# A change to a kernel

A Trainium2 kernel in raw Bass. Each change is traced through the code before it is run; then its result is given, and at the end why.

## The inputs

From the reference program:

~~~python
D_MODEL = 1024
BATCH = 1
SEQ = 256
DEPTH = 2
CHUNK = 64
EPS = 1e-6
HG_HEADS = 4
HG_DK = 128
HG_DV = 128
HG_WIDTH = HG_HEADS * HG_DV
SW_HEADS = 8
KV_HEADS = 2
GROUP = SW_HEADS // KV_HEADS
HEAD_DIM = 64
SW_WIDTH = SW_HEADS * HEAD_DIM
KV_WIDTH = KV_HEADS * HEAD_DIM
WINDOW = 128
W_CHUNKS = WINDOW // CHUNK
IN_WIDTH = 4 * HG_WIDTH + SW_WIDTH + 2 * KV_WIDTH + 2 * D_MODEL
D_FF = 3584
N_EXPERTS = 8
TOP_K = 2
N_DENSE = (DEPTH + 1) // 2
N_MOE = DEPTH // 2
PLE_DIM = 256
kernel_name = "hybrid_hgrn2_swa_moe_trunk"
_drawn_inputs = setup_inputs
def setup_inputs(seed: int = 0) -> dict:
    key = jax.random.key(seed)
    ks = jax.random.split(key, 24)
    f32 = jnp.float32
    def nrm(k, shape, fan_in):
        return jax.random.normal(k, shape, f32) * fan_in ** -0.5
    def gain(k, shape):
        return 1.0 + 0.02 * jax.random.normal(k, shape, f32)
    return {
        "x": jax.random.normal(ks[0], (BATCH, SEQ, D_MODEL), f32),
        "p": jax.random.normal(ks[1], (DEPTH, BATCH, SEQ, PLE_DIM), f32),
        "lb_logits": jax.random.normal(ks[2], (DEPTH, HG_WIDTH), f32),
        "g_mix": gain(ks[3], (DEPTH, D_MODEL)),
        "w_in": nrm(ks[4], (DEPTH, D_MODEL, IN_WIDTH), D_MODEL),
        "q_norm": gain(ks[5], (DEPTH, HEAD_DIM)),
        "k_norm": gain(ks[6], (DEPTH, HEAD_DIM)),
        "sinks": 0.5 * jax.random.normal(ks[7], (DEPTH, SW_HEADS), f32),
        "hgrn_norm": gain(ks[8], (DEPTH, HG_WIDTH)),
        "w_pa": nrm(ks[9], (DEPTH, HG_WIDTH, D_MODEL), HG_WIDTH),
        "w_pb": nrm(ks[10], (DEPTH, SW_WIDTH, D_MODEL), SW_WIDTH),
        "w_o": nrm(ks[11], (DEPTH, D_MODEL, D_MODEL), D_MODEL),
        "g_ffn": gain(ks[12], (DEPTH, D_MODEL)),
        "w_dense_gate": nrm(ks[13], (N_DENSE, D_MODEL, D_FF), D_MODEL),
        "w_dense_up": nrm(ks[14], (N_DENSE, D_MODEL, D_FF), D_MODEL),
        "w_dense_down": nrm(ks[15], (N_DENSE, D_FF, D_MODEL), D_FF),
        "w_router": nrm(ks[16], (N_MOE, D_MODEL, N_EXPERTS), D_MODEL),
        "w_moe_gate": nrm(ks[17], (N_MOE, N_EXPERTS, D_MODEL, D_FF), D_MODEL),
        "w_moe_up": nrm(ks[18], (N_MOE, N_EXPERTS, D_MODEL, D_FF), D_MODEL),
        "w_moe_down": nrm(ks[19], (N_MOE, N_EXPERTS, D_FF, D_MODEL), D_FF),
        "g_ple": gain(ks[20], (DEPTH, D_MODEL)),
        "w_ple_gate": nrm(ks[21], (DEPTH, D_MODEL, D_MODEL), D_MODEL),
        "w_ple_up": nrm(ks[22], (DEPTH, PLE_DIM, D_MODEL), PLE_DIM),
    }
def setup_inputs(seed=0):
    import zlib
    import numpy as np
    out = dict(_drawn_inputs(seed))
    spreads = {}
    factors = {'q_norm': 6.389, 'k_norm': 3.697, 'sinks': 8.0, 'g_ple': 8.0}
    for name, (base, spread) in spreads.items():
        noise = np.random.default_rng([zlib.crc32(name.encode()), seed]).standard_normal(out[name].shape)
        drawn = base * np.exp(spread * noise) if base else spread * noise
        out[name] = __import__('jax').numpy.asarray(drawn.astype(out[name].dtype))
    for name, factor in factors.items():
        out[name] = (out[name] * factor).astype(out[name].dtype)
    return out
~~~

## The kernel

This version passes the check below. Parts that the changes do not touch are left out, as marked.

~~~python
from contextlib import ExitStack
import concourse.bass as bass
from concourse import mybir
ALU = mybir.AluOpType
ACT = mybir.ActivationFunctionType
F32 = mybir.dt.float32
F32R = mybir.dt.float32r
I32 = mybir.dt.int32
U8 = mybir.dt.uint8
AX_X = mybir.AxisListType.X
P = 128
BANK = 512
EPS = 1e-6
CHUNK = 64
# ... lines 15 to 19 left out
TOP_K = 2
RAW_SLOTS = 6
# ... lines 22 to 25 left out
def build_trunk(nc, x_in, p_in, lb_logits, g_mix, w_in, q_norm, k_norm, sinks, hgrn_norm, w_pa, w_pb, w_o,
                g_ffn, w_dense_gate, w_dense_up, w_dense_down, w_router, w_moe_gate, w_moe_up, w_moe_down,
                g_ple, w_ple_gate, w_ple_up, out):
    _, SEQ, D = x_in.shape
# ... lines 30 to 33 left out
    EXPERTS = w_moe_gate.shape[1]
    TILES = SEQ // P
# ... lines 36 to 39 left out
    STEPS = D_FF // BANK
    EXTRA = 3
    ITEMS = EXPERTS + EXTRA + 1
# ... lines 43 to 47 left out
    F, Q, G, QA, KVA, I, GATES = range(7)
# ... lines 49 to 52 left out
    PER_STEP = 2 * KD * BANK // UNIT + BANK // P * D // UNIT
    G_UNITS = KD * BANK // UNIT
    D_UNITS = BANK // P * D // UNIT
    PER_ITEM = STEPS * PER_STEP
# ... lines 57 to 92 left out
    MOE = UP1 + 1
# ... lines 94 to 97 left out
    FIRST_PARTS = [(0, 0, 1), (0, 1, 1), (0, 2, 1), (0, 3, 1), (1, 0, 2), (1, 2, 2)]
# ... lines 99 to 107 left out
    def item_gate(s):
        return 0 if s == 0 else 2 * G_UNITS + (s - 1) * PER_STEP
# ... lines 110 to 113 left out
    with ExitStack() as ctx:
        def sb(name, shape, dt=F32):
            return ctx.enter_context(nc.sbuf_tensor(name, shape, dt))
        def sem(name):
            return ctx.enter_context(nc.semaphore(name))
# ... lines 119 to 126 left out
        arena = sb("arena", [P, 4096 + 3584 + 5120 + 1536 + 1280])
# ... lines 128 to 157 left out
        pick = qk_mem[:, 0:256].rearrange("p (t s) -> p t s", t=TILES)
# ... lines 159 to 162 left out
        column = sb("column", [P, P])
        LEVELS = [16, 8, 4, 2, 1]
        masks = sb("masks", [P, 1 + len(LEVELS), BLOCK], U8)
        int_a = toks[:, 0:P].bitcast(I32)
        int_b = toks[:, P:2 * P].bitcast(I32)
        sw_mask = sb("sw_mask", [P, 2 * P])
        before = sb("before", [P, EXPERTS, EXPERTS])
# ... lines 170 to 179 left out
        CHUNKS = [slice(c * CHUNK, (c + 1) * CHUNK) for c in range(P // CHUNK)]
        minus_half = sb("minus_half", [P, 32])
# ... lines 182 to 197 left out
        pair_a, pair_b = pairs_mem[:, 0], pairs_mem[:, 1]
        rank = sb("rank", [P, TILES, EXPERTS])
        chosen = sb("chosen", [P, TILES, EXPERTS])
        gate_w = sb("gate_w", [P, TILES, EXPERTS])
        top = sb("top", [P, TILES])
        place = sb("place", [P, TILES, EXPERTS])
# ... lines 204 to 212 stand in the diff
        sum_token = sb("sum_token", [P, 1], I32)
# ... lines 214 to 226 stand in the diff
        def last_act(a, part):
            return a[:, 2 * part:2 * part + 2, :].rearrange("p k (t c) -> p k t c", t=TILES)
        def last_act_ps(part):
# ... lines 230 to 234 left out
        first_filled = [sem(f"first{k}_filled") for k in range(UNIT // BANK - 1)]
# ... lines 236 to 246 left out
        vector_step = sem("vector_step")
# ... lines 248 to 256 left out
        gains_loaded = sem("gains_loaded")
        x_gained_ready = sem("x_gained_ready")
        counted = sem("counted")
# ... lines 260 to 265 stand in the diff
        slots_loaded = sem("slots_loaded")
        hT_high = sem("hT_high")
        hT_ready = sem("hT_ready")
# ... lines 269 to 321 left out
        routed = sem("routed")
        picks_ready = sem("picks_ready")
# ... lines 324 to 331 left out
        item_actT = sem("item_actT")
        item_y_done = sem("item_y_done")
# ... lines 334 to 340 stand in the diff
        p_transposed = sem("p_transposed")
        pT_high = sem("pT_high")
# ... lines 343 to 356 left out
        def _(sp):
            for t in range(TILES):
                sp.dma_start(x[:, t, :], x_in[0, t * P:(t + 1) * P, :]).then_inc(x_loaded[t], 16)
            def load_unit(n, source, items=0):
                if n >= RAW_SLOTS:
                    sp.wait_ge(low_ready, n - RAW_SLOTS + 1 + items * PER_ITEM)
                k = source.shape[1]
                dst = raw[:, n % RAW_SLOTS, :].rearrange("p (k n) -> p k n", k=k)
                sp.dma_start(dst, source).then_inc(raw_filled[n % RAW_SLOTS], 16)
# ... lines 366 to 370 left out
            sp.dma_start(sink_row[:, :, :], sinks.unsqueeze(0).to_broadcast([P, DEPTH, SW_HEADS])).then_inc(router_loaded, 16)
# ... lines 372 to 382 left out
            sp.wait_ge(routed, 1)
            count = sp.value_load(n_items_i[0:1, 0:1], min_val=EXPERTS, max_val=EXPERTS + EXTRA)
# ... lines 385 to 398 left out
        def _(pool):
            steps = [0]
            def link(ins):
                steps[0] += 1
                ins.then_inc(pool_step, 1)
                pool.wait_ge(pool_step, steps[0])
# ... lines 405 to 410 left out
            nc.gpsimd.iota(int_b, pattern=[[0, P]], base=0, channel_multiplier=1).then_inc(pool_constants, 1)
            def norm_rstd(n):
                pool.wait_ge(squares_ready, TILES * (n + 1))
                link(nc.gpsimd.tensor_scalar(meansq[:, :], sumsq[:, :], 1.0 / D, EPS, ALU.mult, ALU.add))
                nc.gpsimd.tensor_tensor(rstd[:, :], meansq[:, :], minus_half[:, 0:TILES], ALU.pow).then_inc(rstd_ready, 1)
# ... lines 416 to 419 left out
            def fetch_slots():
                pool.wait_ge(normed_ready, TILES)
                pool.dma_start(x_sum[0:SEQ, :].rearrange("(t p) d -> p t d", p=P), x[:, :, :]).then_inc(sums_stored, 16)
                pool.dma_start(x_sum[SEQ:SEQ + P, :], x[:, 0, :]).then_inc(sums_stored, 16)
                pool.dma_start(x_rows[0:SEQ, :].rearrange("(t p) d -> p t d", p=P), normed[:, :, :]).then_inc(rows_stored, 16)
                pool.dma_start(x_rows[SEQ:SEQ + P, :], normed[:, 0, :]).then_inc(rows_stored, 16)
# ... lines 426 to 456 stand in the diff
                    nc.gpsimd.memset(y_rows, 0.0).then_inc(item_y_ready, 2)
                norm_rstd(3 * layer + 1)
# ... lines 459 to 462 left out
        def _(act_e):
            split = [0]
            def keep_up(used, items=0, end=None):
                while split[0] < (used + SLOTS if end is None else min(used + SLOTS, end)):
                    n = split[0]
                    act_e.wait_ge(raw_filled[n % RAW_SLOTS], 16 * (n // RAW_SLOTS + 1) + items * (16 * PER_ITEM // RAW_SLOTS))
                    if n >= SLOTS:
                        act_e.wait_ge(units_used, n - SLOTS + 1 + items * PER_ITEM)
                    nc.scalar.activation(w_hi[:, n % SLOTS, :], raw[:, n % RAW_SLOTS, :], ACT.Copy).then_inc(high_ready, 1)
                    split[0] += 1
# ... lines 473 to 507 left out
            def mixer(layer):
                base = MIX_AT[layer]
                tasks = len(TASKS) * layer
                def take(c, dst, func, of_heads=False):
# ... lines 512 to 514 left out
                    for t in range(TILES):
# ... lines 516 to 518 left out
                        nc.scalar.activation(dst(t), src, func, scale=rstd[:, t:t + 1]).then_inc(proj_taken, 1)
# ... lines 520 to 625 left out
            def experts():
# ... lines 627 to 643 left out
                count = act_e.value_load(n_items_i[0:1, 0:1], min_val=EXPERTS, max_val=EXPERTS + EXTRA)
                with act_e.Fori(0, count) as t:
# ... lines 646 to 668 left out
                    for half in range(2):
# ... lines 670 to 672 left out
                        else:
                            act_e.wait_ge(units_used, t * PER_ITEM + MOE + PER_ITEM)
# ... lines 675 to 679 left out
            def embedding(layer, items=0):
# ... lines 681 to 693 left out
                else:
                    for piece, (t, half) in enumerate(PIECES):
                        if piece < 3:
                            act_e.wait_ge(out_pieces, 3 * PLE1_OUT + piece + 1)
                        else:
                            act_e.wait_ge(units_used, base + GATE_UNITS + items * PER_ITEM)
# ... lines 700 to 712 left out
            def first_high_part(part):
                n, k, count = FIRST_PARTS[part]
# ... lines 715 to 755 left out
        def _(dve):
            steps = [0]
            def link(ins):
                steps[0] += 1
                ins.then_inc(vector_step, 1)
                dve.wait_ge(vector_step, steps[0])
            split = [0]
            def keep_up(used, items=0, end=None):
                while split[0] < (used + SLOTS if end is None else min(used + SLOTS, end)):
                    n = split[0]
                    dve.wait_ge(high_ready, n + 1 + items * PER_ITEM)
                    nc.vector.tensor_tensor(w_lo[:, n % SLOTS, :], raw[:, n % RAW_SLOTS, :],
                                            w_hi[:, n % SLOTS, :].bitcast(F32), ALU.subtract).then_inc(low_ready, 1)
                    split[0] += 1
            def low(part, full, cols):
                return nc.vector.tensor_tensor(part[1][cols], full, part[0][cols].bitcast(F32), ALU.subtract)
            def first_constants():
                dve.wait_ge(pool_constants, 1)
                nc.vector.tensor_tensor(ident[:, :], int_a, int_b, ALU.is_equal).then_inc(vector_constants, 1)
                dve.wait_ge(params_transposed, 1)
                nc.vector.memset(sw_mask[:, :], 0.0)
                nc.vector.tensor_copy(params[:, 0:PARAM_ROWS], banks(TRB)[:, 0:PARAM_ROWS]).then_inc(params_ready, 1)
                dve.wait_ge(params_ready, 1)
            def bound_exponents():
# ... lines 780 to 783 left out
                nc.vector.tensor_tensor(lb_tmp[:, 2, :], l1, lb_tmp[:, 0, :], ALU.subtract).then_inc(lb_diffs, 1)
            def bounds():
# ... lines 786 to 788 left out
                link(nc.vector.tensor_tensor(lb_tmp[:, 4, :], lb_tmp[:, 1, :], lb_tmp[:, 3, :], ALU.mult))
                link(nc.vector.tensor_tensor(lb_tmp[:, 5, :], lb_tmp[:, 2, :], lb_tmp[:, 3, :], ALU.mult))
                link(nc.vector.tensor_tensor(lb_tmp[:, 5, :], lb_tmp[:, 4, :], lb_tmp[:, 5, :], ALU.add))
                nc.vector.tensor_tensor(lb[:, 0, :], lb_tmp[:, 4, :], lb_tmp[:, 4, :], ALU.subtract)
                link(nc.vector.tensor_tensor(lb[:, 1, :], lb_tmp[:, 5, :], lb_tmp[:, 4, :], ALU.subtract))
                link(nc.vector.tensor_scalar(lb_rest[:, :, :], lb[:, :, :], -1.0, 1.0, ALU.mult, ALU.add))
            def constants():
# ... lines 796 to 807 stand in the diff
                nc.vector.tensor_copy(column[:, :], int_a)
                link(nc.vector.tensor_tensor(later[:, :], int_a, int_b, ALU.is_gt))
                nc.vector.tensor_tensor(add_parts[:, :], ident[0:2 * EXPERTS, 0:EXPERTS], ident[0:2 * EXPERTS, EXPERTS:2 * EXPERTS], ALU.add)
                for own in BLOCKS:
                    nc.vector.tensor_copy(masks[own, 0, :], ident[own, own])
                link(nc.vector.tensor_tensor(int_a, int_a, int_b, ALU.bitwise_xor))
                for own in BLOCKS:
# ... lines 815 to 858 left out
            def weigh(layer, j):
# ... lines 860 to 863 left out
                nc.vector.tensor_tensor(ev[:, :, 1, :], ev[:, :, 1, :], qv[:, :, 1, :], ALU.mult).then_inc(level_ready, 1)
# ... lines 865 to 883 left out
            def head_means(heads, width, squares):
                link(nc.vector.reduce_sum(head_sumsq[:, 0:heads], squares, AX_X))
                nc.vector.tensor_scalar(head_meansq[:, 0:heads], head_sumsq[:, 0:heads], 1.0 / width, EPS,
                                        ALU.mult, ALU.add).then_inc(head_sums, 1)
# ... lines 888 to 898 left out
            def softmax_max(layer, a):
# ... lines 900 to 904 left out
                def own(values):
# ... lines 906 to 912 left out
                nc.vector.tensor_tensor(own(sw_sink), sink, own(sw_max), ALU.subtract).then_inc(sw_max_ready, 1)
            def attention_norm(layer, a):
# ... lines 915 to 921 left out
                nc.vector.tensor_tensor(of_task(qkv[:, t, 0:SW], a, HEAD_DIM),
# ... lines 923 to 925 left out
                                        ALU.mult).then_inc(yb_ready, 1)
            def mixer(layer):
# ... lines 928 to 969 left out
                nc.vector.tensor_scalar(qbT.rearrange("p (b h) t -> p b (h t)", b=2), ps[:, UP:TRB + 1:2, :],
                                        params[:, Q_GAIN + layer:Q_GAIN + layer + 1], HEAD_DIM ** -0.5,
                                        ALU.mult, ALU.mult).then_inc(qkT_ready, 1)
# ... lines 973 to 1020 left out
                def merged_low(g):
                    dve.wait_ge(mergedT_high, 4 * layer + g + 1)
                    low(hT, banks(g).rearrange("p (k t) -> p k t", k=2),
                        (slice(None), slice(2 * g, 2 * g + 2))).then_inc(mergedT_ready, 1)
                for piece, (t, half) in enumerate(PIECES):
# ... lines 1026 to 1033 left out
                    nc.vector.tensor_tensor(branch[:, t, a_cols], branch[:, t, a_cols], branch[:, t, b_cols],
                                            ALU.add).then_inc(merged_ready, 1)
# ... lines 1036 to 1042 left out
            def add_to_x(stage, bank, used, n, gain):
                for piece, (t, half) in enumerate(PIECES):
# ... lines 1045 to 1050 left out
                    nc.vector.tensor_tensor(xv, xv, banks(bank + 2 * t + half), ALU.add).then_inc(x_updated, 1)
            def gain_x(t):
                dve.wait_ge(gains_loaded, 16)
                dve.wait_ge(x_updated, 4 * WO1_OUT + 3 + t)
                nc.vector.tensor_tensor(x_gained[:, t, :], x[:, t, :], gain_rows, ALU.mult).then_inc(x_gained_ready, 1)
            def dense():
                dve.wait_ge(rstd_ready, 2)
                for s in range(STEPS):
                    keep_up(DENSE0 + item_up(s) + G_UNITS - 1)
                    dve.wait_ge(units_used, DENSE0 + item_up(s) + G_UNITS)
                    for t in range(TILES):
                        dve.wait_ge(silu_done, TILES * s + t + 1)
                        nc.vector.scalar_tensor_tensor(act[t], banks(6 + t), rstd[:, t:t + 1], act[t],
                                                       ALU.mult, ALU.mult).then_inc(act_ready, 1)
                    if s < STEPS - 1:
                        keep_up(DENSE0 + (item_down(s - 1) + D_UNITS - 1 if s else item_up(s) + G_UNITS))
                        for t in range(TILES):
                            dve.wait_ge(actT_high, TILES * s + t + 1)
                            low(innerT, banks(6 + t).rearrange("p (k t) -> p k t", k=4),
                                (slice(None), slice(None), slice(t * P, (t + 1) * P))).then_inc(actT_ready, 1)
                for part in range(2):
                    keep_up(DENSE0 + item_down(STEPS - 2) + part)
                    dve.wait_ge(actT_high, TILES * (STEPS - 1) + part + 1)
                    nc.vector.tensor_tensor(last_act(innerT[1], part), last_act_ps(part), last_act(innerT[0], part).bitcast(F32),
                                            ALU.subtract).then_inc(actT_ready, 1)
                keep_up(PLE0 - 2)
                add_to_x(DENSE_OUT, 0, PLE0, 2, PLE_GAIN)
            def route():
                e2 = [P, TILES, EXPERTS, EXPERTS]
                dve.wait_ge(logits_done, 1)
                nc.vector.tensor_copy(logit_parts, banks(GATE)[0:2 * EXPERTS, 0:SEQ]).then_inc(logits_copied, 1)
# ... lines 1082 to 1084 left out
                own = logits[:, :, :].unsqueeze(3).to_broadcast(e2)
                nc.vector.tensor_tensor(pair_a[:, :, :, :], other, own, ALU.is_gt)
                link(nc.vector.tensor_tensor(pair_b[:, :, :, :], other, own, ALU.is_equal))
                link(nc.vector.tensor_tensor(pair_b[:, :, :, :], pair_b[:, :, :, :],
                                             before[:, :, :].unsqueeze(1).to_broadcast(e2), ALU.mult))
                link(nc.vector.tensor_tensor(pair_a[:, :, :, :], pair_a[:, :, :, :], pair_b[:, :, :, :], ALU.add))
                link(nc.vector.reduce_sum(rank[:, :, :], pair_a[:, :, :, :], AX_X))
                nc.vector.tensor_scalar(chosen[:, :, :], rank[:, :, :], TOP_K - 0.5, None, ALU.is_lt).then_inc(chosen_ready, 1)
                gain_x(1)
                dve.wait_ge(places_done, 1)
# ... lines 1095 to 1109 stand in the diff
                link(nc.vector.tensor_tensor(gate_w[:, :, :], gate_w[:, :, :], chosen[:, :, :], ALU.mult))
                link(nc.vector.reduce_sum(top[:, :], gate_w[:, :, :], AX_X))
# ... lines 1112 to 1179 stand in the diff
                        keep_up(MOE + item_up(s) + G_UNITS - (s > 0), t)
                        dve.wait_ge(units_used, t * PER_ITEM + MOE + item_up(s) + G_UNITS)
# ... lines 1182 to 1201 stand in the diff
                        if s == STEPS - 1:
                            actT_low_part(s)
                        if s:
                            keep_up(MOE + item_down(s - 1) + D_UNITS - (s == STEPS - 1), t)
                    keep_up(MOE + PER_ITEM - D_UNITS, t)
                    dve.wait_ge(spread_ready, t + 1)
                    nc.vector.tensor_copy(slot_now[:, :], slot_next[:, :]).then_inc(slot_copied, 1)
                    for half in range(2):
                        dve.wait_ge(gatheredT_high, KD * (t + 1) + 4 * half + 4)
                        low(hT, banks(GATE + half).rearrange("p (k s) -> p k s", k=4),
# ... lines 1212 to 1217 stand in the diff
                        norm_low(5, PLE_GAIN + KD, range(0, 4))
                    dve.wait_ge(item_combined, piece + 1)
                    xv = x[:, tile, half * BANK:(half + 1) * BANK]
                    nc.vector.tensor_tensor(xv, xv, banks(2 * tile + half), ALU.add).then_inc(item_added, 1)
                split[0] -= PER_ITEM
                return count
            def split_p(layer):
                dve.wait_ge(pT_high, layer + 1)
                low(inner, banks(P_BANK[layer]), (slice(None), slice(0, PLE * TILES))).then_inc(pT_ready, 1)
            def embedding(layer, items=0):
# ... lines 1228 to 1237 left out
                for piece, (t, half) in enumerate(PIECES):
# ... lines 1239 to 1251 left out
                    nc.vector.tensor_tensor(x[:, t, cols], x[:, t, cols], ple_gate[:, t, cols], ALU.add).then_inc(x_updated, 1)
            def first_low_part(part):
                n, k, count = FIRST_PARTS[part]
# ... lines 1255 to 1259 left out
                nc.vector.tensor_tensor(w_lo[:, n, cols], raw[:, n, cols], w_hi[:, n, cols].bitcast(F32),
                                        ALU.subtract).then_inc(low_ready if (n, k) in FIRST_ENDS else first_low, 1)
# ... lines 1262 to 1288 left out
        def _(pe):
            def products(o, x_parts, x_cols, n, width, k, cols, first, last, items=0):
# ... lines 1291 to 1293 left out
                elif k == 0 or (n, k) in FIRST_ENDS:
                    pe.wait_ge(low_ready, n + 1 + items * PER_ITEM)
# ... lines 1296 to 1303 left out
            def mm(o, lhsT, rhs, start, stop):
                return nc.tensor.matmul(o, lhsT, rhs, start=start, stop=stop)
# ... lines 1306 to 1593 left out
            def route():
# ... lines 1595 to 1621 left out
                for own in CHUNKS:
                    last = mm(counts[own], ones[:, own], chosen[:, 1, :], False, True)
                last.then_inc(places_done, 1)
            def gather_first():
                pe.wait_ge(picks_ready, 1)
                for k in range(KD):
                    for t in range(TILES):
                        last = mm(banks(GATE, 2)[:, k * P:(k + 1) * P], normed[:, t, k * P:(k + 1) * P], pick[:, t, :],
# ... lines 1630 to 1640 stand in the diff
                   True, True).then_inc(item_combined, 1)
            def flip_summed_x(half):
                pe.wait_ge(item_added, 2 * half + 2)
                flip_half(x, NORM_BANK[2], half, x_transposed)
            def experts():
                route()
                ple_up_tile(1, [(0, 0), (0, 1)])
                pe.wait_ge(normed_ready, TILES)
# ... lines 1649 to 1655 stand in the diff
                    def step_product(first_unit, bank, first=False):
                        for k in range(KD):
                            if first and k % 4 == 0:
                                pe.wait_ge(gatheredT_ready, t * 2 + k // 4 + 1)
                            last = products(banks(bank), hT, columns(k, 0), MOE + first_unit + k // 4, BANK, k % 4,
                                            slice(0, BANK), k == 0, k == KD - 1, t)
# ... lines 1662 to 1672 left out
                    for s in range(STEPS):
                        if s:
                            pe.wait_ge(item_silu, t * STEPS + s)
                        step_product(item_gate(s), GATE, s == 0)
                        if s:
                            flip(s - 1)
# ... lines 1679 to 1687 stand in the diff
                                for half in range(2):
                                    last = down_tile(s - 1, k, half)
                                if k % 2:
# ... lines 1691 to 1710 left out
                pe.wait_ge(spread_ready, count)
                for piece, (t, half) in enumerate(PIECES):
                    pe.wait_ge(item_y_ready, count * 2 + 1 + half)
                    if piece == 3:
                        pe.wait_ge(gatheredT_ready, count * 2 + 2)
# ... lines 1716 to 1744 left out
            count = experts()
# ... lines 1746 to 1765 left out
~~~

## The check

Each version is built for the chip and then run in the instruction-level simulator with its race detector on. The run must end, and the outputs must be finite and agree with the reference within bounds. A version can fail by a data race, a semaphore race, a deadlock, NaN or inf, wrong values, a read of memory that it has not written, or a refusal by the build. The simulator fills memory that was never written with NaN and refuses most reads of bytes that still belong to an earlier tile.

## Change 1, to the kernel above

~~~diff
--- before.py
+++ after.py
@@ -204,9 +204,13 @@
         over = sb("over", [P, EXPERTS])
         over_before = sb("over_before", [P, EXPERTS])
         extra_of = sb("extra_of", [P, EXTRA, EXPERTS])
-        item_place = sb("item_place", [P, TILES, ITEMS])
-        slot_columns = sb("slot_columns", [P, TILES, 1 + ITEMS])
-        item_gate_w = slot_columns[:, :, 0:ITEMS]
+        slot_columns = sb("slot_columns", [P, TILES, 2])
+        slots = sb("slots", [P, ITEMS, 2])
+        entries = sb("entries", [P, TILES, TOP_K, 2])
+        codes = sb("codes", [P, TILES, TOP_K], I32)
+        code_max = sb("code_max", [P, TILES])
+        code_sum = sb("code_sum", [P, TILES])
+        code_base, code_over, code, first_code, first_gate = (pair_b[:, :, n, :] for n in range(5))
         slot_now = sb("slot_now", [P, 3])
         slot_next = sb("slot_next", [P, 3])
         slot_token = sb("slot_token", [P, 1], I32)
@@ -214,13 +218,14 @@
         pad_row = sb("pad_row", [P, 1])
         pad_now = sb("pad_now", [P, 1])
         pool_spare = sb("pool_spare", [P, 1])
-        item_expert = sb("item_expert", [P, ITEMS])
+        extra_expert = sb("extra_expert", [P, EXTRA])
         item_expert_i = sb("item_expert_i", [P, ITEMS], I32)
         n_items = sb("n_items", [P, 1])
         n_items_i = sb("n_items_i", [P, 1], I32)
         ps = ctx.enter_context(nc.psum_tensor("ps", [P, 8, BANK], F32))
         x_rows = nc.dram_tensor("x_rows", [SEQ + P, D], F32)
         x_sum = nc.dram_tensor("x_sum", [SEQ + P, D], F32)
+        slot_rows = nc.dram_tensor("slot_rows", [P * ITEMS, 2], F32)
         GATE, UP, TRA, TRB = 4, 5, 6, 7
         def banks(b, n=1):
             return ps[:, b:b + n, :].rearrange("p b n -> p (b n)")
@@ -260,6 +265,11 @@
         gates_ready = sem("gates_ready")
         rows_stored = sem("rows_stored")
         slots_done = sem("slots_done")
+        pads_written = sem("pads_written")
+        codes_ready = sem("codes_ready")
+        entries_ready = sem("entries_ready")
+        slot_rows_stored = sem("slot_rows_stored")
+        slot_rows_loaded = sem("slot_rows_loaded")
         tokens_ready = sem("tokens_ready")
         spare_written = sem("spare_written")
         slot_copied = sem("slot_copied")
@@ -334,7 +344,6 @@
         item_y_ready = sem("item_y_ready")
         sums_stored = sem("sums_stored")
         sum_token_ready = sem("sum_token_ready")
-        pads_ready = sem("pads_ready")
         x_summed = sem("x_summed")
         item_combined = sem("item_combined")
         item_added = sem("item_added")
@@ -426,31 +435,49 @@
                 pool.wait_ge(rows_stored, 32)
                 pool.wait_ge(sums_stored, 32)
                 nc.gpsimd.memset(pool_spare[:, :], 0.0).then_inc(spare_written, 1)
+                pool.wait_ge(codes_ready, 1)
+                pool.wait_ge(entries_ready, 1)
+                pool.wait_ge(slot_rows_stored, 16)
+                for t in range(TILES):
+                    for n in range(TOP_K):
+                        pool.wait_ge(spare_written, TOP_K * t + n + 1)
+                        nc.gpsimd.tensor_tensor(pool_spare[:, :], minus_half[:, 0:1], minus_half[:, 0:1],
+                                                ALU.add).then_inc(spare_written, 1)
+                        nc.gpsimd.indirect_dma_start(out=slot_rows[:, :], out_offset=bass.IndirectOffsetOnAxis(codes[:, t, n:n + 1], 0),
+                                                     in_=entries[:, t, n, :], in_offset=None).then_inc(slot_rows_stored, 16)
+                pool.wait_ge(slot_rows_stored, 16 + 16 * TILES * TOP_K)
+                pool.wait_ge(spare_written, TILES * TOP_K + 1)
+                nc.gpsimd.tensor_tensor(pool_spare[:, :], minus_half[:, 0:1], minus_half[:, 0:1], ALU.add).then_inc(spare_written, 1)
+                pool.dma_start(slots[:, :, :], slot_rows[:, :].rearrange("(s i) c -> s i c", i=ITEMS)).then_inc(slot_rows_loaded, 16)
+                spares = TILES * TOP_K + 2
                 pool.wait_ge(routed, 1)
                 count = pool.value_load(n_items_i[0:1, 0:1], min_val=EXPERTS, max_val=EXPERTS + EXTRA)
                 with pool.Fori(0, count) as t:
                     pool.wait_ge(item_y_ready, t * 2 + 2)
                     pool.wait_ge(sums_stored, t * 16 + 32)
                     pool.wait_ge(sum_token_ready, t + 1)
-                    pool.wait_ge(spare_written, t * 2 + 1)
+                    pool.wait_ge(spare_written, t * 2 + spares)
                     nc.gpsimd.tensor_tensor(pool_spare[:, :], minus_half[:, 0:1], minus_half[:, 0:1],
                                             ALU.add).then_inc(spare_written, 1)
                     nc.gpsimd.indirect_dma_start(out=x_sum[:, :], out_offset=bass.IndirectOffsetOnAxis(sum_token[:, 0:1], 0),
                                                  in_=y_rows, in_offset=None, compute_op=ALU.add).then_inc(sums_stored, 16)
                     pool.wait_ge(tokens_ready, t + 1)
-                    pool.wait_ge(spare_written, t * 2 + 2)
+                    pool.wait_ge(spare_written, t * 2 + spares + 1)
                     nc.gpsimd.tensor_tensor(pool_spare[:, :], minus_half[:, 0:1], minus_half[:, 0:1],
                                             ALU.add).then_inc(spare_written, 1)
                     nc.gpsimd.indirect_dma_start(out=x_slots, out_offset=None, in_=x_rows[:, :],
                                                  in_offset=bass.IndirectOffsetOnAxis(slot_token[:, 0:1], 0)).then_inc(slots_loaded, 16)
                 pool.wait_ge(sums_stored, count * 16 + 32)
-                pool.wait_ge(spare_written, count * 2 + 1)
+                pool.wait_ge(spare_written, count * 2 + spares)
                 nc.gpsimd.tensor_tensor(pool_spare[:, :], minus_half[:, 0:1], minus_half[:, 0:1], ALU.add).then_inc(spare_written, 1)
                 pool.dma_start(x[:, :, :], x_sum[0:SEQ, :].rearrange("(t p) d -> p t d", p=P)).then_inc(x_summed, 16)
             for layer in range(DEPTH):
                 norm_rstd(3 * layer)
                 heads_rstd(2 * layer, TILES * (SW_HEADS + KV_HEADS))
                 heads_rstd(2 * layer + 1, TILES * HEADS)
+                if layer == 0:
+                    pool.wait_ge(pads_written, 1)
+                    pool.dma_start(slot_rows[:, :].rearrange("(s i) c -> s i c", i=ITEMS), slots[:, :, :]).then_inc(slot_rows_stored, 16)
                 if layer:
                     pool.wait_ge(merged_transposed, 4 * DEPTH)
                     pool.dma_start(gain_rows, g_ffn[layer:layer + 1, :].to_broadcast([P, D])).then_inc(gains_loaded, 16)
@@ -796,12 +823,16 @@
                 keep_up(MIX0 + 1)
                 dve.wait_ge(router_high, 1)
                 nc.vector.tensor_tensor(router_parts[:, :, 1, :], router[:, :, :], router_parts[:, :, 0, :].bitcast(F32), ALU.subtract)
-                link(nc.vector.tensor_copy(slot_columns[:, 0, ITEMS:ITEMS + 1], int_b[:, 0:1]))
-                link(nc.vector.tensor_scalar(slot_columns[:, 0, ITEMS:ITEMS + 1], slot_columns[:, 0, ITEMS:ITEMS + 1], -float(SEQ), None, ALU.add))
-                nc.vector.tensor_scalar(slot_columns[:, 1, ITEMS:ITEMS + 1], slot_columns[:, 0, ITEMS:ITEMS + 1], float(P), None, ALU.add)
-                nc.vector.tensor_scalar(sum_token[:, :], slot_columns[:, 0, ITEMS:ITEMS + 1], 2.0 * SEQ, None,
-                                        ALU.add).then_inc(sum_token_ready, 1)
-                nc.vector.tensor_scalar(pad_row[:, :], slot_columns[:, 0, ITEMS:ITEMS + 1], float(SEQ), None, ALU.add)
+                link(nc.vector.tensor_copy(pad_row[:, :], int_b[:, 0:1]))
+                for t in range(TILES):
+                    nc.vector.tensor_scalar(slot_columns[:, t, 1:2], pad_row[:, :], float(t * P - SEQ), None, ALU.add)
+                    nc.vector.tensor_scalar(entries[:, t, :, 0], pad_row[:, :].to_broadcast([P, TOP_K]), float(t * P), None, ALU.add)
+                nc.vector.tensor_scalar(sum_token[:, :], pad_row[:, :], float(SEQ), None, ALU.add).then_inc(sum_token_ready, 1)
+                nc.vector.memset(slots[:, :, 1], 0.0)
+                nc.vector.tensor_scalar(slots[:, :, 0], pad_row[:, :].to_broadcast([P, ITEMS]), float(SEQ), None,
+                                        ALU.add).then_inc(pads_written, 1)
+                nc.vector.tensor_scalar(item_expert_i[:, 0:EXPERTS], int_a[:, 0:EXPERTS], 0, None, ALU.add)
+                nc.vector.memset(item_expert_i[:, EXPERTS:ITEMS], 0)
                 nc.vector.memset(sw_mask[0:CHUNK, 0:CHUNK], MASKED)
                 nc.vector.memset(sw_mask[0:CHUNK, 3 * CHUNK:4 * CHUNK], MASKED)
                 nc.vector.memset(sw_mask[CHUNK:P, 0:2 * CHUNK], MASKED)
@@ -1095,15 +1126,15 @@
                 place_ps = banks(TRA)[:, 0:TILES * EXPERTS].rearrange("p (t e) -> p t e", t=TILES)
                 count_ps = banks(TRA)[:, TILES * EXPERTS:(TILES + 1) * EXPERTS]
                 link(nc.vector.scalar_tensor_tensor(place[:, :, :], place_ps, 1.0, chosen[:, :, :], ALU.add, ALU.mult))
-                link(nc.vector.tensor_scalar(item_place[:, :, 0:EXPERTS], place[:, :, :], -1.0, None, ALU.add))
-                make_picks(slice(0, 1))
+                for t in range(TILES):
+                    last = nc.vector.tensor_scalar(pick[:, t, :], column[:, :], 1.0, place[:, t, 0:1], ALU.add, ALU.is_equal)
+                last.then_inc(picks_ready, 1)
                 link(nc.vector.reduce_max(top[:, :], logits[:, :, :], AX_X))
                 nc.vector.tensor_tensor(gate_w[:, :, :], logits[:, :, :], top[:, :].unsqueeze(2).to_broadcast([P, TILES, EXPERTS]),
                                         ALU.subtract).then_inc(top_ready, 1)
                 link(nc.vector.tensor_scalar(over[:, :], count_ps, P + 0.5, None, ALU.is_gt))
                 link(nc.vector.reduce_sum(n_items[:, :], over[:, :], AX_X))
                 nc.vector.tensor_scalar(n_items_i[:, :], n_items[:, :], float(EXPERTS), None, ALU.add).then_inc(counted, 1)
-                extra_places()
                 dve.wait_ge(counted, 1)
                 count = dve.value_load(n_items_i[0:1, 0:1], min_val=EXPERTS, max_val=EXPERTS + EXTRA)
                 dve.wait_ge(route_exps, TILES)
@@ -1112,68 +1143,75 @@
                 link(nc.vector.reciprocal(top[:, :], top[:, :]))
                 link(nc.vector.tensor_tensor(gate_w[:, :, :], gate_w[:, :, :],
                                              top[:, :].unsqueeze(2).to_broadcast([P, TILES, EXPERTS]), ALU.mult))
-                nc.vector.tensor_copy(item_gate_w[:, :, 0:EXPERTS], gate_w[:, :, :]).then_inc(gates_ready, 1)
-                extra_gates()
+                nc.vector.tensor_copy(slot_columns[:, :, 0:1], gate_w[:, :, 0:1]).then_inc(gates_ready, 1)
                 return count
-            def extra_places():
+            def place_codes():
+                tokens = [P, TILES, EXPERTS]
                 pa1 = pair_a[:, 0, :, :]
                 link(nc.vector.tensor_tensor(pa1, over[:, :].unsqueeze(1).to_broadcast([P, EXPERTS, EXPERTS]), before[:, :, :], ALU.mult))
                 link(nc.vector.reduce_sum(over_before[:, :], pa1, AX_X))
+                shift = pair_a[:, 1, 0, :]
+                link(nc.vector.scalar_tensor_tensor(code_base, column[:, 0:EXPERTS].unsqueeze(1).to_broadcast(tokens), 1.0 - ITEMS,
+                                                    chosen[:, :, :], ALU.add, ALU.mult))
+                nc.vector.scalar_tensor_tensor(code, place[:, :, :], float(ITEMS), code_base, ALU.mult, ALU.add)
+                link(nc.vector.scalar_tensor_tensor(shift, column[:, 0:EXPERTS], float(ITEMS * P - EXPERTS), over_before[:, :],
+                                                    ALU.add, ALU.subtract))
+                link(nc.vector.scalar_tensor_tensor(code_over, place[:, :, :], P + 0.5, shift.unsqueeze(1).to_broadcast(tokens),
+                                                    ALU.is_gt, ALU.mult))
+                link(nc.vector.tensor_tensor(code, code, code_over, ALU.subtract))
+                nc.vector.reduce_sum(code_sum[:, :], code, AX_X)
+                link(nc.vector.reduce_max(code_max[:, :], code, AX_X))
+                nc.vector.tensor_tensor(first_code, code, code_max[:, :].unsqueeze(2).to_broadcast(tokens), ALU.is_equal)
+                nc.vector.tensor_scalar(codes[:, :, 0], code_max[:, :], -1.0, None, ALU.add)
+                nc.vector.scalar_tensor_tensor(codes[:, :, 1], code_sum[:, :], -1.0, code_max[:, :], ALU.add,
+                                               ALU.subtract).then_inc(codes_ready, 1)
+            def place_gates():
+                link(nc.vector.tensor_tensor(first_gate, gate_w[:, :, :], first_code, ALU.mult))
+                nc.vector.reduce_sum(entries[:, :, 0, 1], first_gate, AX_X)
+                link(nc.vector.tensor_tensor(first_code, gate_w[:, :, :], first_gate, ALU.subtract))
+                nc.vector.reduce_sum(entries[:, :, 1, 1], first_code, AX_X).then_inc(entries_ready, 1)
+            def extras():
+                link(nc.vector.tensor_tensor(over[:, :], over[:, :], column[:, 0:EXPERTS], ALU.mult))
                 for r in range(EXTRA):
                     last = nc.vector.scalar_tensor_tensor(extra_of[:, r, :], over_before[:, :], float(r), over[:, :],
                                                           ALU.is_equal, ALU.mult)
                 link(last)
-                nc.vector.tensor_tensor(pair_a[:, :, 0:EXTRA, :], place[:, :, :].unsqueeze(2).to_broadcast([P, TILES, EXTRA, EXPERTS]),
-                                        extra_of[:, :, :].unsqueeze(1).to_broadcast([P, TILES, EXTRA, EXPERTS]), ALU.mult)
-            def extra_gates():
-                pairs = [P, TILES, EXTRA, EXPERTS]
-                extra = extra_of[:, :, :].unsqueeze(1).to_broadcast(pairs)
-                link(nc.vector.tensor_tensor(pair_b[:, :, 0:EXTRA, :], gate_w[:, :, :].unsqueeze(2).to_broadcast(pairs), extra, ALU.mult))
-            def extras():
-                nc.vector.memset(item_place[:, :, ITEMS - 1:ITEMS], -1.0)
-                link(nc.vector.reduce_sum(item_place[:, :, EXPERTS:ITEMS - 1], pair_a[:, :, 0:EXTRA, :], AX_X))
-                dve.wait_ge(slots_done, 1)
-                nc.vector.memset(item_gate_w[:, :, ITEMS - 1:ITEMS], 0.0)
-                nc.vector.reduce_sum(item_gate_w[:, :, EXPERTS:ITEMS - 1], pair_b[:, :, 0:EXTRA, :], AX_X)
-                nc.vector.tensor_scalar(item_place[:, :, EXPERTS:ITEMS - 1], item_place[:, :, EXPERTS:ITEMS - 1],
-                                        -1.0 - P, None, ALU.add)
-                nc.vector.memset(item_expert[:, :], 0.0)
-                link(nc.vector.tensor_tensor(pair_a[:, 0, 0:EXTRA, :], extra_of[:, :, :],
-                                             column[:, 0:EXPERTS].unsqueeze(1).to_broadcast([P, EXTRA, EXPERTS]), ALU.mult))
-                nc.vector.tensor_copy(item_expert[:, 0:EXPERTS], column[:, 0:EXPERTS])
-                link(nc.vector.reduce_sum(item_expert[:, EXPERTS:ITEMS - 1], pair_a[:, 0, 0:EXTRA, :], AX_X))
-                nc.vector.tensor_copy(item_expert_i[:, :], item_expert[:, :]).then_inc(routed, 1)
-                dve.wait_ge(routed, 1)
-            def make_picks(item):
-                for t in range(TILES):
-                    last = nc.vector.tensor_scalar(pick[:, t, :], column[:, :], item_place[:, t, item], None, ALU.is_equal)
-                last.then_inc(picks_ready, 1)
-            def take_slots(dst, item):
-                table = banks(TRB)
-                nc.vector.tensor_copy(dst[:, 0:1], table[:, item])
-                nc.vector.tensor_scalar(dst[:, 1:2], table[:, ITEMS:ITEMS + 1], float(SEQ), None, ALU.add)
-                return nc.vector.tensor_scalar(dst[:, 2:3], table[:, ITEMS:ITEMS + 1], float(SEQ - P), None, ALU.add)
+                link(nc.vector.reduce_sum(extra_expert[:, :], extra_of[:, :, :], AX_X))
+                nc.vector.tensor_copy(item_expert_i[:, EXPERTS:ITEMS - 1], extra_expert[:, :]).then_inc(routed, 1)
             def gathered_low(half):
                 dve.wait_ge(gatheredT_high, 4 * half + 4)
                 low(hT, banks(GATE + half).rearrange("p (k s) -> p k s", k=4),
                     (slice(None), slice(4 * half, 4 * half + 4), slice(0, P))).then_inc(gatheredT_ready, 1)
+            def first_slots():
+                dve.wait_ge(slots_done, 1)
+                table = banks(TRB)[:, 1:2]
+                nc.vector.tensor_copy(slot_now[:, 0:1], banks(TRB)[:, 0:1])
+                nc.vector.tensor_scalar(slot_now[:, 1:2], table, float(SEQ), None, ALU.add)
+                nc.vector.tensor_scalar(slot_now[:, 2:3], table, float(SEQ - P), None, ALU.add)
+                link(nc.vector.tensor_scalar(pad_now[:, :], table, 0.0, pad_row[:, 0:1], ALU.is_equal, ALU.mult))
+                link(nc.vector.scalar_tensor_tensor(slot_token[:, :], table, float(SEQ), pad_now[:, :], ALU.add, ALU.add))
             def experts():
                 count = route()
                 gathered_low(0)
                 keep_up(UP1)
                 gathered_low(1)
-                extras()
-                table = banks(TRB)[:, ITEMS:ITEMS + 1]
-                link(nc.vector.tensor_scalar(pad_now[:, :], table, 0.0, pad_row[:, 0:1], ALU.is_equal, ALU.mult))
-                nc.vector.scalar_tensor_tensor(slot_token[:, :], table, float(SEQ), pad_now[:, :], ALU.add, ALU.add)
-                link(take_slots(slot_now, slice(0, 1)))
                 keep_up(MOE - 1)
-                with dve.Fori(0, count) as t:
+                def item(t, first=False):
                     def actT_low_part(s):
                         dve.wait_ge(item_actT_high, t * STEPS + s + 1)
                         low(innerT, banks(TRA).rearrange("p (k t) -> p k t", k=4),
                             (slice(None), slice(None), slice(s % 2 * P, (s % 2 + 1) * P))).then_inc(item_actT, 1)
                     for s in range(STEPS):
+                        if first and s == 0:
+                            keep_up(MOE, t)
+                            first_slots()
+                        if first and s == 1:
+                            keep_up(MOE + item_gate(s), t)
+                            place_codes()
+                            keep_up(MOE + item_gate(s) + 1, t)
+                            place_gates()
+                            keep_up(MOE + item_gate(s) + 2, t)
+                            extras()
                         keep_up(MOE + item_gate(s) + G_UNITS, t)
                         if s:
                             actT_low_part(s - 1)
@@ -1182,20 +1220,17 @@
                         dve.wait_ge(item_silu, t * STEPS + s + 1)
                         nc.vector.scalar_tensor_tensor(act[s % 2], act[s % 2], slot_now[:, 0:1], banks(UP),
                                                        ALU.mult, ALU.mult).then_inc(item_act, 1)
-                        if s == 0:
-                            make_picks(bass.ds(t + 1, 1))
-                        if s == 2:
-                            dve.wait_ge(slots_done, t + 2)
+                        if s == 3:
+                            dve.wait_ge(slot_rows_loaded, 16)
                             dve.wait_ge(sums_stored, t * 16 + 48)
                             nc.vector.tensor_copy(sum_token[:, :], slot_token[:, :]).then_inc(sum_token_ready, 1)
-                            nc.vector.tensor_scalar(pad_now[:, :], banks(TRB)[:, ITEMS:ITEMS + 1], 0.0, pad_row[:, 0:1],
-                                                    ALU.is_equal, ALU.mult).then_inc(pads_ready, 1)
                             dve.wait_ge(sum_token_ready, t + 2)
-                            dve.wait_ge(pads_ready, t + 1)
-                            nc.vector.scalar_tensor_tensor(slot_token[:, :], banks(TRB)[:, ITEMS:ITEMS + 1], float(SEQ),
-                                                           pad_now[:, :], ALU.add, ALU.add).then_inc(tokens_ready, 1)
-                            take_slots(slot_next, bass.ds(t + 1, 1))
-                        if s == 3:
+                            token = slots[:, bass.ds(t + 1, 1), 0]
+                            nc.vector.tensor_copy(slot_token[:, :], token).then_inc(tokens_ready, 1)
+                            nc.vector.tensor_copy(slot_next[:, 0:1], slots[:, bass.ds(t + 1, 1), 1])
+                            nc.vector.tensor_copy(slot_next[:, 1:2], token)
+                            nc.vector.tensor_scalar(slot_next[:, 2:3], token, -float(P), None, ALU.add)
+                        if s == 4:
                             nc.vector.tensor_scalar(spread[:, 0:P], column[:, :], slot_now[:, 1:2], None, ALU.is_equal)
                             nc.vector.tensor_scalar(spread[:, P:2 * P], column[:, :], slot_now[:, 2:3], None,
                                                     ALU.is_equal).then_inc(spread_ready, 1)
@@ -1212,6 +1247,10 @@
                             (slice(None), slice(4 * half, 4 * half + 4), slice(0, P))).then_inc(gatheredT_ready, 1)
                     keep_up(MOE + PER_ITEM - 1, t)
                     dve.wait_ge(slot_copied, t + 1)
+                item(0, True)
+                split[0] -= PER_ITEM
+                with dve.Fori(1, count) as t:
+                    item(t)
                 dve.wait_ge(x_summed, 16)
                 for piece, (tile, half) in enumerate(PIECES):
                     if piece == 3:
@@ -1630,11 +1669,10 @@
                                   t == 0, t == TILES - 1)
                     if k % 4 == 3:
                         last.then_inc(gathered, 1)
-            def slot_table(columns_of):
+            def slot_table():
                 for n in range(TILES):
-                    for slots in CHUNKS:
-                        last = mm(banks(TRB)[slots, columns_of], pick[:, n, slots], slot_columns[:, n, columns_of],
-                                  n == 0, n == TILES - 1)
+                    for own in CHUNKS:
+                        last = mm(banks(TRB)[own, 0:2], pick[:, n, own], slot_columns[:, n, :], n == 0, n == TILES - 1)
                 last.then_inc(slots_done, 1)
             def spread_piece(t, half):
                 mm(banks(2 * t + half), spread[:, t * P:(t + 1) * P], y_rows[:, half * BANK:(half + 1) * BANK],
@@ -1649,7 +1687,7 @@
                 gather_first()
                 ple_up_tile(1, [(1, 0), (1, 1)])
                 pe.wait_ge(gates_ready, 1)
-                slot_table(slice(0, 1 + ITEMS, ITEMS))
+                slot_table()
                 pe.wait_ge(counted, 1)
                 count = pe.value_load(n_items_i[0:1, 0:1], min_val=EXPERTS, max_val=EXPERTS + EXTRA)
                 with pe.Fori(0, count) as t:
@@ -1679,9 +1717,7 @@
                         step_product(item_up(s), UP)
                         if s == 1:
                             pe.wait_ge(item_y_ready, t * 2 + 2)
-                            pe.wait_ge(picks_ready, t + 2)
                             pe.wait_ge(ple_up_taken, TILES)
-                            slot_table(slice(0, 1 + ITEMS))
                         if s:
                             pe.wait_ge(item_actT, t * STEPS + s)
                             for k in range(4):
~~~

### Trace

1. Hunks in order.
- Buffers: `item_place`, `item_expert` and the wide `slot_columns` go. `slots`, `entries`, `codes`, `code_max`, `code_sum`, `extra_expert` and DRAM `slot_rows` come. Five views `code_base … first_gate` lie over `pair_b[:, :, 0..4, :]`.
- Semaphores: five are added and `pads_ready` is removed.
- GPSIMD: four indirect scatters into `slot_rows`, one load back into `slots`, the `spare_written` offsets, and a pad store in layer 0.
- Vector `constants`: pads, token columns, `item_expert_i`.
- Vector `route`: picks come from `place`; one gate column.
- New helpers `place_codes`, `place_gates`, `extras`, `first_slots`.
- Vector `experts`: item 0 is unrolled, then `Fori(1, count)`; the slot work moves to s == 3 and the spread to s == 4.
- TensorE: `slot_table` runs once, two columns wide; the in-loop table and its `picks_ready` wait go.

2. Are the code numbers right? For a chosen expert `e` at 1-based `place`, `code_base` is `e + 1 - ITEMS`, with ITEMS = 8 + 3 + 1 = 12. Thus `code = (place-1)*12 + e + 1`, and 0 where not chosen. Past 128, `shift = e + 12*128 - 8 - over_before`, which leaves `(place-129)*12 + 8 + over_before + 1`. The row is one less, matching `"(s i) c -> s i c"`. The maximum gives the first choice, and sum - 1 - maximum gives the second. All values are below 2^24, so fp32 holds them.

3. Are the pads right? `slots[:, :, 0]` is `pad_row + SEQ`, row 256 + s, within the 384 rows of `x_rows`; the gate is 0. The memset precedes the instruction that increments `pads_written`, and GPSIMD waits for it. The first real write of `entries[:, t, :, 0]` follows `link(... pad_row ...)`. `sum_token` becomes `pad_row + 256`, the old value. `item_expert_i[:, 0:8]` is taken from `int_a` before the later xor changes it.

4. GPSIMD counts. The memset makes `spare_written` 1. The four scatter turns wait for 1, 2, 3, 4 and leave 5. The wait `TILES * TOP_K + 1` is 5, and the next add leaves 6 = `spares`. The loop waits for 6 and 7 at t = 0, then 8 and 9, and the tail for `count*2 + 6`. These agree.
The stores: pads give 16, four scatters make 80, and the load waits for `16 + 16*4 = 80`, the full sum of that semaphore. The pad store is itself awaited at 16 before any scatter is issued.

5. Can the four scatters collide? They are issued without waiting for one another, since each wait is only on `spare_written`. The Trainium skill says DMAs on one engine are not ordered. Their rows are distinct codes, though: each (expert, place) pair has one token, and one token's two codes differ. The bytes are therefore disjoint.

6. Does item 0 keep the unit accounting? The passing code runs `keep_up(UP1)` with MOE = UP1 + 1, so `split` enters at MOE - 1 + SLOTS. `item(0, True)` adds PER_ITEM and the new subtraction removes it. The traced loop body adds it again and the kept subtraction removes it. `Fori(1, count)` then uses `t * PER_ITEM` offsets consistently.

7. Could late `routed` block the start of item 0? `routed` now follows `keep_up(MOE + item_gate(1) + 2, t)`, and the sync queue waits for `routed` before its count. How many item-0 units it loads earlier is in left-out lines, as is what ScalarE awaits before its own count. The passing code already needed some item-0 units before `routed`. The printed lines do not decide this.

8. The s == 3 block. It needs `slot_rows_loaded` 16, which needs codes, entries and the pad store, all produced by s == 1 or earlier. `sums_stored` 48 at t = 0 needs the first accumulate: `item_y_ready` 2 from the memset, `sum_token_ready` 1 and `routed`, all available by then. No cycle appears in the printed part. `slot_token` is rewritten only after `sum_token_ready` t + 2, which orders the copy that read it.

9. First slots. `first_slots` waits for `slots_done` 1; TensorE's table waits for `gates_ready`, whose producer writes `slot_columns[:, :, 0:1]`. The `table` reads are one PSUM input each. `pad_now` is linked before `slot_token` uses it.

10. Vector's own dependencies in `place_codes`. `pa1`, `over_before` and `code_base` are linked. `code` is unlinked, but the next `shift` is linked, and its wait covers the earlier instruction. `code_over` and the subtraction are linked. `code_sum` is covered by the linked `code_max`. After that come three instructions with no link: `first_code` (is_equal), `codes[:, :, 0]`, and `codes[:, :, 1]`, which increments `codes_ready`. Who waits for `codes_ready`? Only `pool.wait_ge(codes_ready, 1)`; the vector queue never does.

11. Who reads `first_code` next? `place_gates` opens with `link(nc.vector.tensor_tensor(first_gate, gate_w[:, :, :], first_code, ALU.mult))`. The `link` wait comes after that instruction, so it does not protect its input. Does the `keep_up` between the two calls supply an order?
UNIT covers four k-blocks of 512, so G_UNITS = 2 and item_gate(1) = 4. At s = 0 the split already reached MOE + 4 + SLOTS, which makes the `keep_up` before `place_codes` empty. The next one handles n = MOE + 4 + SLOTS and waits `high_ready` n + 1.

12. Does that `high_ready` depend on a vector instruction at or after `first_code`? ScalarE's copy waits for `raw_filled` and for `units_used` MOE + 5. The raw load waits for `low_ready` n - 5, and all n earlier `low_ready` increments come before `first_code`. TensorE's first gate unit of step 1 needs `item_silu` 1 and earlier low parts. GPSIMD may have seen `codes_ready`, but it then waits for `entries_ready`. So no path leads from completion of `first_code` back to its reader.

13. Is program order enough? The Trainium skill, on VectorE, says its DRAIN does not make a same-engine read after write safe and that a semaphore removes the hazard. It also records that one intervening instruction removed the stale read in its measurement, and here two small ones and a 2048-column subtract intervene. On silicon the values would probably be right. The check asks for ordering, however, and the surrounding code waits on the same queue for such pairs: `gain_x` waits for `x_updated`, and `dve.wait_ge(counted, 1)` precedes the count load.

14. Remaining pairs. In `place_gates` the rewrite of `first_code` follows the linked read, and its reduction follows a link. `extras` links `over`, `extra_of` and `extra_expert`. The memory behind `pairs_mem` is in a left-out line, so its use beside item 0 cannot be judged.

15. Weighing. Arithmetic, counters and scatter ordering close. The open fault is the unordered write and read of `first_code` (`pair_b[:, :, 3, :]`), present on every schedule because the missing wait is static. The forecast is a data race reported at `place_gates` in item 0, step 1. The doubt is whether the intervening instructions satisfy the detector.

Verdict before the run: it fails with a data race (chance of passing: 32 in 100).

### Result

The version failed with a data race.

~~~text
RaceCondition: Single-core race (core 0)
READ(arena) without proper synchronization with prior op WRITE(arena) which is DVE instruction #531, but this READ is only synchronized with DVE instructions through #530.
Prior Instruction I-2873 : DVE TensorTensor wait:S[vector_step]>=101 out=[dt.float32@arena_set+12952:[[15616, 128], [64, 2], [1, 8]]] in=[dt.float32@arena_set+12944:[[15616, 128], [64, 2], [1, 8]], dt.float32@code_max_set:[[2, 128], [1, 2], [0, 8]]] op=AluOpType.is_equal 
Current Instruction I-2878 : DVE TensorTensor out=[dt.float32@arena_set+12960:[[15616, 128], [64, 2], [1, 8]]] in=[dt.float32@gate_w_set:[[16, 128], [1, 16]], dt.float32@arena_set+12952:[[15616, 128], [64, 2], [1, 8]]] op=AluOpType.mult  update:S[vector_step]++1
~~~

## Trying a fix

Steps 10 and 11 found it: WRITE #531 at `arena_set+12952` is `first_code`, `is_equal` against `code_max`; the READ is the `mult` by `gate_w` into `first_gate`, ordered only through #530, the linked `code_max`. `place_gates` must first wait for `codes_ready`, which follows #531 on the same queue.

~~~diff
--- before.py
+++ after.py
@@ -1167,4 +1167,5 @@
                                                ALU.subtract).then_inc(codes_ready, 1)
             def place_gates():
+                dve.wait_ge(codes_ready, 1)
                 link(nc.vector.tensor_tensor(first_gate, gate_w[:, :, :], first_code, ALU.mult))
                 nc.vector.reduce_sum(entries[:, :, 0, 1], first_gate, AX_X)
~~~

The last `codes` write increments `codes_ready` and follows `first_code`, so the wait covers #531. It precedes the wait on the same queue, needs no other engine and changes no count, so it adds no deadlock. The remaining risk is hidden behind the first fault: the four scatters into `slot_rows` overlap in time and may be judged by whole tensor, and `routed` now needs one more unit. The other printed pairs in these helpers are linked. Chance of passing: 76 in 100.

The patched version passed the check.

The pass confirms that the missing order on `first_code` was the only fault the check finds; the patched version was not run on a chip. It cures the fault: the wait stands before the read and after `keep_up`, whose subtract stays free to overlap. It also covers both `codes` writes, slightly more than the pair needs. In the forecast, "one more unit" holds from the first run's stop; against the passing version it is seven.

## Why change 1 failed

The rule comes from the message: a read needs synchronization with the earlier write even on one engine, and a wait that follows the read is too late for it. Before the change, `extra_gates` wrote its product into `pair_b` inside a `link`, and the bare product in `extra_places` was followed by linked instructions in `route` before `extras` read it.

On a chip harm is unlikely, not run: the Trainium skill's VectorE text says the DRAIN does not make such a read safe, but that one intervening DVE instruction removed the stale read when measured. At least two instructions, the two `codes` writes, stand between here. That is a measurement, not a guarantee.

The trace in hindsight. Steps 10 to 12 decided it: the unlinked `first_code` write, the `link` that comes too late, and the `high_ready` wait that does not reach back.

One slip in step 1: "New helpers `place_codes`, `place_gates`, `extras`, `first_slots`". `extras` already stood in the kernel before the change and was rewritten.

Step 11's empty `keep_up` rests on `item_up`, whose definition is left out. Steps 7 and 14 left open the sync queue's units and the memory behind `pairs_mem`.

The first result settles step 15's doubt: the intervening instructions do not satisfy the detector. The pass of the patched version settles steps 7 and 14 for the simulator alone, and agrees with step 5 on the four scatters.

To carry over. When new Vector code is split into helpers, trace each value from its write to its first read on that same queue, and check that a completion wait or an explicit drain lies between them; a `link` around the reader waits too late, `keep_up` helps only where its `high_ready` wait reaches back to the write, and a semaphore awaited only by another engine gives no order by itself.
